# A change to a kernel

A Trainium2 kernel in raw Bass. Each change is traced through the code before it is run; then its result is given, and at the end why.

## The inputs

From the reference program:

~~~python
D_MODEL = 1024
BATCH = 1
SEQ = 512
DEPTH = 2
GRID_W = 64
CTX_LEN = 256
HEAD_DIM = 64
NA_HEADS = 4
NA_WIN_R = 8
NA_WIN_C = 16
NA_QCB = 16
NA_BAND = 32
FNET_GROUPS = 4
FNET_GROUP_DIM = 64
SWA_HEADS = 4
SWA_KV_HEADS = 2
SWA_WINDOW = 128
SWA_BLOCK = 128
HGRN_HEADS = 4
HGRN_DK = 64
HGRN_DV = 64
HGRN_CHUNK = 64
ROPE_THETA = 10000.0
EPS = 1e-6
W_A = NA_HEADS * HEAD_DIM
W_B = FNET_GROUPS * FNET_GROUP_DIM
W_C = SWA_HEADS * HEAD_DIM
W_C_KV = SWA_KV_HEADS * HEAD_DIM
W_DK = HGRN_HEADS * HGRN_DK
W_DV = HGRN_HEADS * HGRN_DV
D_MIX = W_A + W_B + W_C + W_DV
IN_SPLITS = (W_A, W_A, W_A, W_B, W_C, W_C_KV, W_C_KV, W_DK, W_DK, W_DK, W_DV, W_DV)
D_IN = sum(IN_SPLITS)
D_FF = -(-8 * D_MODEL // (3 * 256)) * 256
kernel_name = "hybrid_natten_fnet_swa_hgrn2_dit"
F32 = jnp.float32
_drawn_inputs = setup_inputs
def setup_inputs(seed: int = 0) -> dict:
    key = jax.random.key(seed)
    ks = jax.random.split(key, 20)
    nrm = lambda k, shape, s: jax.random.normal(k, shape, F32) * s
    return {
        'x': nrm(ks[0], (BATCH, SEQ, D_MODEL), 1.0),
        'c': nrm(ks[1], (BATCH, D_MODEL), 1.0),
        'ctx': nrm(ks[2], (BATCH, CTX_LEN, D_MODEL), 1.0),
        'c_ctx': nrm(ks[3], (D_MODEL,), 1.0),
        'w_ada': nrm(ks[4], (DEPTH, D_MODEL, 6 * D_MODEL), 0.5 * D_MODEL ** -0.5),
        'b_ada': nrm(ks[5], (DEPTH, 6 * D_MODEL), 0.02),
        'g_pre_mix': 1.0 + nrm(ks[6], (DEPTH, D_MODEL), 0.1),
        'g_post_mix': 1.0 + nrm(ks[7], (DEPTH, D_MODEL), 0.1),
        'g_pre_ffn': 1.0 + nrm(ks[8], (DEPTH, D_MODEL), 0.1),
        'g_post_ffn': 1.0 + nrm(ks[9], (DEPTH, D_MODEL), 0.1),
        'w_in': nrm(ks[10], (DEPTH, D_MODEL, D_IN), D_MODEL ** -0.5),
        'w_out': nrm(ks[11], (DEPTH, D_MIX, D_MODEL), D_MIX ** -0.5),
        'na_rpb': nrm(ks[12], (DEPTH, NA_HEADS, 2 * NA_WIN_R - 1, 2 * NA_WIN_C - 1), 0.2),
        'w_fnet': nrm(ks[13], (DEPTH, W_B, W_B), W_B ** -0.5),
        'swa_sink': nrm(ks[14], (DEPTH, SWA_HEADS), 1.0),
        'hgrn_lb_logits': nrm(ks[15], (2, DEPTH, W_DK), 1.0),
        'hgrn_norm_g': 1.0 + nrm(ks[16], (DEPTH, W_DV), 0.1),
        'w_ffn_in': nrm(ks[17], (DEPTH, D_MODEL, 2 * D_FF), D_MODEL ** -0.5),
        'w_ffn_out': nrm(ks[18], (DEPTH, D_FF, D_MODEL), D_FF ** -0.5),
    }
def setup_inputs(seed=0):
    import zlib
    import numpy as np
    out = dict(_drawn_inputs(seed))
    spreads = {}
    factors = {'na_rpb': 8.0, 'swa_sink': 8.0, 'hgrn_lb_logits': 3.341}
    for name, (base, spread) in spreads.items():
        noise = np.random.default_rng([zlib.crc32(name.encode()), seed]).standard_normal(out[name].shape)
        drawn = base * np.exp(spread * noise) if base else spread * noise
        out[name] = __import__('jax').numpy.asarray(drawn.astype(out[name].dtype))
    for name, factor in factors.items():
        out[name] = (out[name] * factor).astype(out[name].dtype)
    return out
~~~

## The kernel

This version passes the check below. Parts that the changes do not touch are left out, as marked.

~~~python
from contextlib import ExitStack
import numpy as np
import concourse.bass as bass
from concourse import mybir
from concourse.alu_op_type import AluOpType as ALU
ACT = mybir.ActivationFunctionType
AX_X = mybir.AxisListType.X
F32 = mybir.dt.float32
F32R = mybir.dt.float32r
U8 = mybir.dt.uint8
P = 128
D = 1024
NC = D // P
LAT, CTX = 512, 256
TOK = LAT + CTX
DEPTH = 2
DFF = 2816
GRID_W, ROWS = 64, LAT // 64
# ... lines 19 to 23 left out
N_PROJ, N_PROJ_CTX = 22, 12
# ... lines 25 to 28 left out
FFN_CHUNKS = (8, 8, 6)
RING = 3
N_OUT = NC
SH1, SC1, GT1, SH2, SC2, GT2 = (NC * i for i in range(6))
N_ADA = 6 * NC
ADA_FIRST = (SC1 + NC) // 2
G_PRE_MIX, G_POST_MIX, G_PRE_FFN, G_POST_FFN = range(4)
RPB_W = 64
RPB_PAD = 16
BAND = 32
BAND0 = (0, 8, 24, 32)
LEVELS = 7
ROOT_TABLES = "natural_log_exp_and_others"
# ... lines 42 to 47 stand in the diff
    g += N_PROJ // 2
    at["wout"] = g
    g += N_OUT // 2
    for p, kc in enumerate(FFN_CHUNKS):
# ... lines 52 to 57 left out
N_PAIRS = tile_counts(DEPTH - 1)["end"]
# ... lines 59 to 80 left out
def pieces(T):
    return ((0, HALF, 0), (HALF, TOK, 512)) if T == TOK else ((0, LAT, 0),)
def product_of(bank, T):
    return bank[:].rearrange("p (b t) -> p b t", b=2)[:, :, 0:HALF] if T == TOK else bank[:, 0:LAT]
def as_product(row, T):
    return row.rearrange("p (b t) -> p b t", b=2) if T == TOK else row
def attention_plan(kind, layer):
    return [(True, t) for t in range(4)] + ([(False, t) for t in range(2)] if layer < DEPTH - 1 else [])
def hybrid_kernel(nc, xT, cvec, wstream, adaT, badaT, gT, rpb, wf, sink, lbT, hgT, dftL, dftC, dftD, rotm,
                  rope, swamask, namask, lvmask, sqc, out):
    with ExitStack() as ctx:
        def sem(name):
            return ctx.enter_context(nc.semaphore(name))
# ... lines 94 to 98 left out
        def at(name, shape, dt, base, off=0):
            return nc.alloc_sbuf_tensor_at(name, shape, dt, offset=base + off)
        CH = TOK * 4
# ... lines 102 to 106 left out
        h_hi = at("h_hi", [P, NC, TOK], F32R, r_h)
        h_lo = at("h_lo", [P, NC, TOK], F32R, r_h, NC * CH)
        u_t = at("u_t", [P, N_PROJ, TOK], F32, r_big)
        u_at = r_big
        hid_hi = at("hid_hi", [P, 8, TOK], F32R, r_big)
        hid_lo = at("hid_lo", [P, 8, TOK], F32R, r_big, 8 * CH)
        sq = at("sq", [P, 2, TOK], F32, r_big, 16 * CH)
        tmp = at("tmp", [P, 2, TOK], F32, r_big, 18 * CH)
        lnms = at("lnms", [P, TOK], F32, r_big, 20 * CH)
        rstd = at("rstd", [P, TOK], F32, r_big, 21 * CH)
        f_t = at("f_t", [P, NC, TOK], F32, r_f)
# ... lines 118 to 130 left out
        ones, ident, blockones = consts[:, 0], consts[:, 1], consts[:, 2]
# ... lines 132 to 135 left out
        col_sh = small("col_sh", [P, NC, 2])
        col_sc = small("col_sc", [P, NC, 2])
        col_gs = small("col_gs", [P, NC, 2])
        col_gg = small("col_gg", [P, NC, 2])
        eps_c = small("eps_c", [P, 1])
# ... lines 141 to 148 left out
        nb = small("nb", [P, 3, 2])
# ... lines 150 to 189 left out
        psum = ctx.enter_context(nc.psum_tensor("psum", [P, 4096], F32))
        ps = [psum[:, 1024 * i:1024 * i + 1024] for i in range(4)]
# ... lines 192 to 195 left out
        w_hi_done, w_lo_done = sem("w_hi_done"), sem("w_lo_done")
        blk_done = sem("block_product_done")
        bank_free = [sem(f"block_bank_free{u}") for u in range(2)]
        hid_hi_done, hid_lo_done = sem("hid_hi_done"), sem("hid_lo_done")
        ada_ld = [sem(f"ada_loaded{u}") for u in range(2)]
        ada_done, ada_copied = sem("ada_products_done"), sem("ada_copied")
# ... lines 202 to 204 left out
        s_out = sem("output_stored")
        consts_done = sem("small_consts_done")
        dve_chain, act_chain, pool_chain = sem("dve_chain"), sem("act_chain"), sem("pool_chain")
        sq_sum = sem("squares_summed")
        ada_0_ld = [sem(f"ada_first_loaded{k}") for k in range(ADA_FIRST)]
        ada_0_done = sem("ada_first_done")
        sq_ready, sq_used = sem("squares_ready"), sem("squares_used")
        rstd_ready = sem("rstd_ready")
# ... lines 213 to 218 stand in the diff
        at_ld, rope_ld = sem("swa_masks_loaded"), sem("rope_tables_loaded")
        na_ld = [sem(f"na_bias_loaded{u}") for u in range(2)]
        na_mask = sem("na_mask_loaded")
        na_bias, na_st = sem("na_bias_ready"), sem("na_block_staged")
        at_pre, at_pre_c = sem("attention_v_transposed"), sem("attention_v_copied")
# ... lines 224 to 242 left out
        TP = [tile_counts(l) for l in range(DEPTH)]
        full = [l < DEPTH - 1 for l in range(DEPTH)]
        width = [TOK if f else LAT for f in full]
        MIXERS = 3
        MIX_ORDER = (6, 7, 0, 1, 4, 5, 2, 3)
# ... lines 248 to 283 left out
        LEVEL_AT = [0, 0] + [TOK - (TOK >> i) for i in range(1, LEVELS)]
        def tile_source(k):
            for l in range(DEPTH):
                b = k - 2 * TP[l]["proj"]
# ... lines 288 to 293 stand in the diff
        @block.sync
        def _(sp):
            for v in range(2):
                sp.dma_start(c_b[:, v], bass.AP(cvec.tensor, v * D, [[0, P], [1, D]])).then_inc(s_cin, 16)
# ... lines 298 to 308 left out
            def bias_table(l, cb):
                if cb >= 2:
                    sp.wait_ge(na_bias, 4 * l + cb - 1)
                for rq in range(ROWS):
                    off = (l * 15 + 7 - rq) * 4 * RPB_W + BAND0[cb] - 16 * cb + RPB_PAD
                    src = bass.AP(rpb.tensor, off, [[1, 16], [RPB_W, 4 * ROWS], [1, BAND]])
                    dst = na_r[16 * rq:16 * rq + 16, cb % 2].rearrange("p (n c) -> p n c", c=BAND)
# ... lines 316 to 325 left out
            first = RING
            for l in range(DEPTH):
# ... lines 328 to 331 left out
                sp.wait_ge(blk_done, first_out)
                sp.dma_start(sw_m[:], swamask).then_inc(at_ld, 16)
                for cb in range(2, 4):
                    bias_table(l, cb)
# ... lines 336 to 345 stand in the diff
                for q in range(p0, p0 + n):
                    for u in range(2):
                        pool.wait_ge(ada_done, 4 * q + (2 * u - 1))
                        pool.dma_start(ada_w[:, u], adaT[2 * ADA_ORDER[q] + (2 * ADA_FIRST + u)]).then_inc(ada_ld[u], 16)
            chain = [0]
            def link(ins):
# ... lines 352 to 366 stand in the diff
                half = xT.rearrange("(k c p) t -> k p c t", k=2, p=P)[k]
                pool.dma_start(x[:, NC // 2 * k:NC // 2 * (k + 1)], half).then_inc(x_ld[k], 16)
# ... lines 369 to 375 left out
            for l in range(DEPTH):
# ... lines 377 to 407 left out
                pool.wait_ge(mix_done, MIXERS * l + 3)
                tp, T = TP[l], width[l]
# ... lines 410 to 419 stand in the diff
            def link(ins):
                chain[0] += 1
                ins.then_inc(act_chain, 1)
                act.wait_ge(act_chain, chain[0])
            def split_hi(k):
                if k < N_TILES:
                    act.wait_ge(raw_ld[k % RING], 16 * (k // RING + 1))
# ... lines 427 to 433 stand in the diff
                    act.activation(as_product(dst[:, b0 + b, 0:T], T), product_of(ps[b % 2], T), ACT.Copy)\
                       .then_inc(bank_free[b % 2], 1)
            def project(l, b):
# ... lines 437 to 448 stand in the diff
                    for k in range(NC):
                        if k == NC // 2 and b < N_PROJ - 2:
                            split_hi(g0 + b + 2)
                        for _ in range(STEPS[l][b][k]):
                            next(steps)
                    project(l, b)
                    if b >= N_PROJ - 2:
                        split_hi(g0 + b + 2)
                    if PROJ_ORDER[b] == GD + 1:
                        act.preload_act_table_set(ROOT_TABLES)
            def recurrence(l):
# ... lines 460 to 489 left out
                for p in range(2):
                    act.wait_ge(hg_a[p], 8 * l + 8)
                    act.wait_ge(hg_m[p], 7 * l + 7)
                    for diag in range(2):
                        for g in range(2):
                            r, at0 = slice(64 * g, 64 * g + 64), 64 * (g if diag else 1 - g)
                            src = hd[p][r] if diag else ps[2 + p][r, :].rearrange("p (h t) -> p h t", h=2)
# ... lines 497 to 512 left out
                for p in range(2):
                    act.wait_ge(hg_ms[p], l + 1)
                    link(act.activation(hms[:, 0:T], ps[2 + p][:, 0:T], ACT.Ln, bias=eps_c[:, 0:1], scale=1.0 / HD))
                    link(act.activation(hkt[p][:, 1, 0:T], hms[:, 0:T], ACT.Exp, scale=-0.5))
                    act.sem_inc(hg_rs[p], 1)
                    yield
# ... lines 519 to 533 stand in the diff
                    act.activation(hid_hi[:, i, 0:T], tmp[:, 1, 0:T], ACT.Copy).then_inc(hid_hi_done, 1)
            nsq, nn = [0], [0]
            def mean_square(src, T, ready):
                for c in range(NC):
                    ready(c)
                    if nsq[0] >= 2:
                        act.wait_ge(sq_used, nsq[0] - 1)
                    act.activation(sq[:, c % 2, 0:T], src[:, c, 0:T], ACT.Square).then_inc(sq_ready, 1)
                    nsq[0] += 1
                inverse_root(T)
            def inverse_root(T):
# ... lines 545 to 554 stand in the diff
                    for lo, hi, v in STREAMS[:2 if T == TOK else 1]:
                        act.wait_ge(scaled, nn[0] + 1)
                        nn[0] += 1
                        act.activation(h_hi[:, c, lo:hi], tmp[:, c % 2, lo:hi], ACT.Identity,
                                       bias=col_sh[:, c, v:v + 1]).then_inc(hhi_ready, 1)
            def attention(l):
# ... lines 561 to 564 left out
                for s in range(U + 2):
# ... lines 566 to 572 left out
                    if s < U:
                        n = key_count(*tiles[s // 2])
                        last = KEYS + (s >= s_swa)
# ... lines 576 to 591 left out
            for l in range(DEPTH):
                tp, T = TP[l], width[l]
                if l == 0:
                    act.wait_ge(s_in, 16 * 6)
                    act.wait_ge(consts_done, 1)
# ... lines 597 to 604 stand in the diff
                    act.wait_ge(fn_a, sum(width[:l]) // P + j + 1)
                    act.activation(fn_ab[:, j], ps[j % 2][:, 0:512], ACT.Copy).then_inc(fn_abe, 1)
# ... lines 607 to 637 stand in the diff
                    pe.wait_ge(bank_free[u], g0 + 1)
                for n, k in enumerate(order):
                    ready(n)
                    for u in range(2):
# ... lines 642 to 661 stand in the diff
                        mm = passes(2 * g0 + b, k, h_hi, h_lo, block_width(l, PROJ_ORDER[b]), k == 0, k == NC - 1)
                        if k == NC - 1:
                            mm.then_inc(blk_done, 1)
                        for _ in range(STEPS[l][b][k]):
                            next(steps)
            nsq = [0]
            def mean_square(T):
                for c in range(NC):
                    pe.wait_ge(sq_ready, nsq[0] + 1)
                    for lo, hi, _ in STREAMS[:2 if T == TOK else 1]:
                        mm = pe.matmul(ps[2][:, lo:hi], ones, sq[:, c % 2, lo:hi], start=c == 0, stop=c == NC - 1)
# ... lines 673 to 686 stand in the diff
                done = sum(width[:l]) // P
# ... lines 688 to 740 left out
            def attention(l):
# ... lines 742 to 744 left out
                def scores(s):
                    kind, lat, i = tiles[s // 2]
                    L = local_keys(kind)
# ... lines 748 to 899 left out
            hh = [0]
            def chunks_split(parts):
                base = hh[0]
                hh[0] += NC * parts
                return lambda k: pe.wait_ge(hlo_ready, base + (k + 1) * parts)
            for l in range(DEPTH):
# ... lines 906 to 927 stand in the diff
            def link(ins):
                chain[0] += 1
                ins.then_inc(dve_chain, 1)
                dve.wait_ge(dve_chain, chain[0])
            def split_lo(k):
                if k < N_TILES:
                    dve.wait_ge(w_hi_done, k + 1)
                    dve.tensor_tensor(w_lo[:, k % RING].rearrange("p c n -> p (c n)"), raw[:, k % RING],
                                      w_hi[:, k % RING].rearrange("p c n -> p (c n)").bitcast(F32), ALU.subtract)\
                       .then_inc(w_lo_done, 1)
            def ada_pair(q):
                l, ql = (ADA_ORDER[q] + ADA_FIRST) // (N_ADA // 2), (ADA_ORDER[q] + ADA_FIRST) % (N_ADA // 2)
                dve.wait_ge(ada_copied, q + 1)
                for u in range(2):
                    dve.wait_ge(ada_ld[u], 16 * q + 16)
                    for v in range(2):
                        dve.wait_ge(ada_done, 4 * q + (2 * u + v + 1))
                        dve.tensor_tensor_reduce(ps[3][:], ada_w[:, u], c_b[:, v], 1.0, 0.0, ALU.mult, ALU.add,
                                                 ada_t[:, u, v:v + 1]).then_inc(ada_done, 1)
# ... lines 947 to 968 stand in the diff
                    dve.wait_ge(hid_hi_done, i + (q0 + 1))
                    dve.tensor_tensor(as_product(tmp[:, 1, 0:T], T), as_product(tmp[:, 0, 0:T], T), product_of(ps[1], T),
                                      ALU.mult).then_inc(bank_free[1], 1)
                    split_lo(k + 3)
# ... lines 973 to 980 stand in the diff
            def gain(l, which):
                return gcol[:, l, which].unsqueeze(2).to_broadcast([P, NC, 2])
            nrs, nhi, nlo, nm, nx = [0], [0], [0], [0], [0]
            def pre_norm(l, sh, sc, g, T):
# ... lines 985 to 989 left out
                st = STREAMS[:2 if T == TOK else 1]
                for c in range(NC + 1):
# ... lines 992 to 997 left out
                    if c:
                        for lo, hi, v in st:
                            nhi[0] += 1
                            nlo[0] += 1
                            dve.wait_ge(hhi_ready, nhi[0])
                            dve.scalar_tensor_tensor(h_lo[:, c - 1, lo:hi], tmp[:, (c - 1) % 2, lo:hi],
# ... lines 1004 to 1027 stand in the diff
                dve.wait_ge(na_ld[cb % 2], 16 * ROWS * (2 * l + cb // 2 + 1))
                for h in range(4):
# ... lines 1030 to 1032 left out
                    ins = dve.scalar_tensor_tensor(v, r, 1.0 / SCALE, m, ALU.mult, ALU.add)
# ... lines 1034 to 1137 left out
            def level_masks():
                dve.wait_ge(hg_ld, 16)
                for g in range(2):
                    r, t = slice(64 * g, 64 * g + 64), slice(64 * g, 64 * g + 64)
                    dve.tensor_tensor(hmask[r], hmask_f[r, 0:LEVELS - 1, t], hmask_f[r, LEVELS:2 * LEVELS - 1, t], ALU.add)\
                       .then_inc(hg_mc, 1)
                link(dve.tensor_tensor(ident64[:], ident[:, 0:64], ident[:, 64:128], ALU.add))
                dve.wait_ge(hg_mc, 2)
# ... lines 1146 to 1152 stand in the diff
                    level_masks()
                steps = recurrence(l)
                for b in range(N_ALONE, N_PROJ):
                    for k in range(NC):
                        if k == NC // 2:
                            split_lo(2 * g0 + b + 2)
                        for _ in range(STEPS[l][b][k]):
                            next(steps)
            def recurrence(l):
# ... lines 1162 to 1185 left out
                for p in range(2):
# ... lines 1187 to 1195 left out
                    for d in range(2):
                        ins = dve.tensor_tensor(hq[p][:, 1 - d, 0:T], u_t[:, QD + p, 0:T],
# ... lines 1198 to 1259 left out
            def gate_bounds():
# ... lines 1261 to 1263 left out
                for j in range(2):
                    ins = dve.tensor_tensor(lbt[:, j], lbc[:, :, j], lb[:], ALU.subtract)
# ... lines 1266 to 1283 left out
            for u in range(2):
                dve.wait_ge(w_hi_done, u + 1)
                dve.tensor_tensor(w_lo[:, u].rearrange("p c n -> p (c n)"), raw[:, u],
                                  w_hi[:, u].rearrange("p c n -> p (c n)").bitcast(F32), ALU.subtract)\
                   .then_inc(w_lo_done, 1)
            dve.wait_ge(s_in, 16 * 6)
            for k in range(2):
                dve.wait_ge(x_ld[k], 16)
# ... lines 1292 to 1301 stand in the diff
                for u in range(2):
                    dve.wait_ge(bank_free[u], tp["wout"] + 1)
                attention(l)
                for n, c in enumerate(MIX_ORDER):
# ... lines 1306 to 1308 left out
                    nlo[0] += 1
                    dve.wait_ge(hhi_ready, nhi[0])
                    dve.tensor_tensor(h_lo[:, c, 0:T], f_t[:, c, 0:T], h_hi[:, c, 0:T].bitcast(F32),
# ... lines 1312 to 1331 stand in the diff
    t[:, :w.shape[0] // P] = w.reshape(-1, P, P).transpose(1, 0, 2)
    return t.reshape(P, NC * P)
def _weight_stream(w_in, w_out, w_ffn_in, w_ffn_out):
    tiles = []
    swa = np.r_[0:64, 128:192, 64:128, 192:256] + 8 * P
    cols = [range(P * b, P * b + P) for b in (2, 3, 4, 5, 10, 11, 14, 15, 16, 17, 18, 19, 0, 1, 6, 7)]
# ... lines 1338 to 1342 left out
        for kc in FFN_CHUNKS:
# ... lines 1344 to 1359 left out
    first = d % 32 < 16
# ... lines 1361 to 1412 left out
~~~

## The check

Each version is built for the chip and then run in the instruction-level simulator with its race detector on. The run must end, and the outputs must be finite and agree with the reference within bounds. A version can fail by a data race, a semaphore race, a deadlock, NaN or inf, wrong values, a read of memory that it has not written, or a refusal by the build. The simulator fills memory that was never written with NaN and refuses most reads of bytes that still belong to an earlier tile.

## Change 1, to the kernel above

~~~diff
--- before.py
+++ after.py
@@ -42,6 +42,9 @@
 KEYS = 640
 STREAMS = ((0, LAT, 0), (LAT, TOK, 1))
 HALF = TOK // 2
+TAIL, HEAD = 3, 3
+def norm_parts(T):
+    return ((LAT, TOK, 1, 512), (0, LAT, 0, 0)) if T == TOK else ((0, T // 2, 0, 0), (T // 2, T, 0, 512))
 def tile_counts(layer):
     g = layer * 49
     at = {"proj": g}
@@ -213,6 +216,7 @@
         scaled = sem("scaled_ready")
         hhi_ready, hlo_ready = sem("h_hi_ready"), sem("h_lo_ready")
         x_upd, pn_m = sem("x_updated"), sem("post_norm_scaled")
+        tail_done, tail_free = sem("tail_first_part_done"), sem("tail_first_part_free")
         mix_done = sem("mixer_done")
         fn_ld, fn_a, fn_abe = sem("fnet_loaded"), sem("fnet_channels"), sem("fnet_channels_copied")
         fn_t, fn_te, fn_o = sem("fnet_tokens"), sem("fnet_tokens_copied"), sem("fnet_out")
@@ -288,6 +292,10 @@
                 if 0 <= b < N_PROJ:
                     return k - b + PROJ_ORDER[b]
             return k
+        def tail_bank(j):
+            return ps[(1, 0, 3)[j]]
+        def head_bank(j):
+            return ps[3] if j == HEAD - 1 else ps[j % 2]
         STEPS = [steps_after(l) for l in range(DEPTH)]
         def first_units(k):
             return ada_0[0][:, 2 * k:2 * k + 2] if k < 6 else ada_0[1][:, 2 * k - 12:2 * k - 10]
@@ -336,10 +344,11 @@
                 first = first_out + RING
             stream(first, N_TILES)
             outT = out.rearrange("(c p) t -> p c t", p=P)
-            for c in range(0, NC, 2):
-                sp.wait_ge(x_upd, 2 * DEPTH * NC - NC + c + 2)
-                sp.dma_start(outT[:, c:c + 2], x[:, c:c + 2, 0:LAT]).then_inc(s_out, 16)
-            sp.wait_ge(s_out, 16 * NC // 2)
+            for p, (lo, hi, _, _) in enumerate(norm_parts(LAT)):
+                for c in range(0, NC, 2):
+                    sp.wait_ge(x_upd, 2 * NC * (2 * DEPTH - 1) + NC * p + c + 2)
+                    sp.dma_start(outT[:, c:c + 2, lo:hi], x[:, c:c + 2, lo:hi]).then_inc(s_out, 16)
+            sp.wait_ge(s_out, 16 * NC)
         @block.gpsimd
         def _(pool):
             def ada_loads(p0, n):
@@ -352,15 +361,25 @@
                 chain[0] += 1
                 ins.then_inc(pool_chain, 1)
                 pool.wait_ge(pool_chain, chain[0])
+            def square(b, lo, hi):
+                f = f_t[:, b, lo:hi]
+                link(pool.tensor_tensor(sq[:, 1 if b == 0 else 0, lo:hi], f, f, ALU.mult))
+                if b:
+                    link(pool.tensor_tensor(sq[:, 1, lo:hi], sq[:, 1, lo:hi], sq[:, 0, lo:hi], ALU.add))
             def squares(g0, b0, n, T):
-                for b in range(b0, min(b0 + n, N_OUT - 1)):
+                for b in range(b0, min(b0 + n, N_OUT - TAIL)):
                     pool.wait_ge(bank_free[b % 2], g0 + b // 2 + 2)
-                    f = f_t[:, b, 0:T]
-                    link(pool.tensor_tensor(sq[:, 1 if b == 0 else 0, 0:T], f, f, ALU.mult))
-                    if b:
-                        link(pool.tensor_tensor(sq[:, 1, 0:T], sq[:, 1, 0:T], sq[:, 0, 0:T], ALU.add))
-                    if b == N_OUT - 2:
-                        pool.sem_inc(sq_sum, 1)
+                    square(b, 0, T)
+            def tail_squares(g0, T, nb):
+                for p, (lo, hi, _, _) in enumerate(norm_parts(T)):
+                    for j in range(TAIL - 1):
+                        b = N_OUT - TAIL + j
+                        if p == 0:
+                            pool.wait_ge(tail_free, TAIL * nb + j + 1)
+                        else:
+                            pool.wait_ge(bank_free[b % 2], g0 + b // 2 + 2)
+                        square(b, lo, hi)
+                    pool.sem_inc(sq_sum, 1)
             pool.dma_start(consts[:], sqc.rearrange("k p n -> p k n")).then_inc(s_in, 16)
             pool.wait_ge(ada_0_ld[0], 16)
             for k in range(2):
@@ -410,10 +429,13 @@
                 if l == 0:
                     ada_loads(11, 1)
                     squares(tp["wout"], 0, N_OUT, T)
+                    tail_squares(tp["wout"], T, 2 * l)
                     ada_loads(12, 28)
                 else:
                     squares(tp["wout"], 0, N_OUT, T)
+                    tail_squares(tp["wout"], T, 2 * l)
                 squares(tp["out", len(FFN_CHUNKS) - 1], 0, N_OUT, T)
+                tail_squares(tp["out", len(FFN_CHUNKS) - 1], T, 2 * l + 1)
         @block.scalar
         def _(act):
             chain = [0]
@@ -427,7 +449,7 @@
                     act.activation(w_hi[:, k % RING].rearrange("p c n -> p (c n)"), raw[:, k % RING], ACT.Copy)\
                        .then_inc(w_hi_done, 1)
             def copy_phase(g0, n, dst, b0, T):
-                for b in range(2 * n):
+                for b in range(n):
                     k = 2 * g0 + b
                     split_hi(k + 2)
                     act.wait_ge(blk_done, k + 1)
@@ -437,12 +459,13 @@
                 blk = PROJ_ORDER[b]
                 T = block_width(l, blk)
                 act.wait_ge(blk_done, 2 * TP[l]["proj"] + b + 1)
-                act.activation(as_product(u_t[:, blk, 0:T], T), product_of(ps[b % 2], T),
+                act.activation(as_product(u_t[:, blk, 0:T], T), product_of(head_bank(b) if l else ps[b % 2], T),
                                ACT.Silu if blk >= QD else ACT.Copy).then_inc(bank_free[b % 2], 1)
             def projections(l):
                 g0 = 2 * TP[l]["proj"]
                 for b in range(N_ALONE):
-                    split_hi(g0 + b + 2)
+                    if l == 0 or b + 2 >= HEAD:
+                        split_hi(g0 + b + 2)
                     project(l, b)
                 steps = recurrence(l)
                 for b in range(N_ALONE, N_PROJ):
@@ -519,15 +542,16 @@
                 for _ in range(7):
                     yield
             def splits_only(g0, n):
-                for b in range(2 * n):
+                for b in range(n):
                     split_hi(2 * g0 + b + 2)
-            def ffn_in(g0, n, T):
+            def ffn_in(g0, n, T, head):
                 for i in range(n):
                     k = 2 * (g0 + i)
-                    split_hi(k + 2)
+                    if i or not head:
+                        split_hi(k + 2)
                     act.wait_ge(blk_done, k + 1)
                     act.wait_ge(bank_free[1], i + (g0 + 1))
-                    act.activation(as_product(tmp[:, 0, 0:T], T), product_of(ps[0], T), ACT.Silu)\
+                    act.activation(as_product(tmp[:, 0, 0:T], T), product_of(head_bank(2 * i) if head else ps[0], T), ACT.Silu)\
                        .then_inc(bank_free[0], 1)
                     split_hi(k + 3)
                     act.wait_ge(bank_free[1], i + (g0 + 2))
@@ -545,10 +569,66 @@
                 act.wait_ge(sq_used, nsq[0])
                 link(act.activation(lnms[:, 0:T], ps[2][:, 0:T], ACT.Ln, bias=eps_c[:, 0:1], scale=1.0 / D))
                 act.activation(rstd[:, 0:T], lnms[:, 0:T], ACT.Exp, scale=-0.5).then_inc(rstd_ready, 1)
-            def late_mean_square(T):
-                act.activation(lnms[:, 0:T], f_t[:, NC - 1, 0:T], ACT.Square).then_inc(sq_ready, 1)
-                nsq[0] += 1
-                inverse_root(T)
+            def part_root(part):
+                lo, hi, _, at0 = part
+                act.wait_ge(sq_used, nsq[0])
+                link(act.activation(lnms[:, lo:hi], ps[2][:, at0:at0 + hi - lo], ACT.Ln, bias=eps_c[:, 0:1], scale=1.0 / D))
+                act.activation(rstd[:, lo:hi], lnms[:, lo:hi], ACT.Exp, scale=-0.5).then_inc(rstd_ready, 1)
+            def norm_by_parts(g0, T, nb, evict, pre):
+                parts = norm_parts(T)
+                end = g0 + N_OUT // 2 + 1
+                def copied(p, j):
+                    if not evict:
+                        return
+                    b = N_OUT - TAIL + j
+                    lo, hi, _, at0 = parts[p]
+                    if p == 0:
+                        act.wait_ge(tail_done, TAIL * nb + j + 1)
+                    else:
+                        act.wait_ge(blk_done, 2 * g0 + b + 1)
+                    act.activation(f_t[:, b, lo:hi], tail_bank(j)[:, at0:at0 + hi - lo], ACT.Copy)\
+                       .then_inc(bank_free[b % 2] if p else tail_free, 1)
+                def post_root(p):
+                    lo, hi, _, _ = parts[p]
+                    if p == 0:
+                        act.wait_ge(tail_free, TAIL * nb + TAIL)
+                    else:
+                        for u in range(2):
+                            act.wait_ge(bank_free[u], end)
+                    act.activation(lnms[:, lo:hi], f_t[:, NC - 1, lo:hi], ACT.Square).then_inc(sq_ready, 1)
+                    nsq[0] += 1
+                    part_root(parts[p])
+                def pre_root(p):
+                    lo, hi, _, _ = parts[p]
+                    for c in range(NC if pre else 0):
+                        act.wait_ge(x_upd, 2 * NC * nb + NC * p + c + 1)
+                        act.wait_ge(sq_used, nsq[0] - 1)
+                        act.activation(sq[:, c % 2, lo:hi], x[:, c, lo:hi], ACT.Square).then_inc(sq_ready, 1)
+                        nsq[0] += 1
+                    if pre:
+                        part_root(parts[p])
+                def normed_hi(p, c0, c1):
+                    lo, hi, v, _ = parts[p]
+                    for c in range(c0, c1 if pre else c0):
+                        act.wait_ge(scaled, nn[0] + 1)
+                        nn[0] += 1
+                        act.activation(h_hi[:, c, lo:hi], tmp[:, c % 2, lo:hi], ACT.Identity,
+                                       bias=col_sh[:, c, v:v + 1]).then_inc(hhi_ready, 1)
+                for j in range(TAIL):
+                    copied(0, j)
+                post_root(0)
+                pre_root(0)
+                copied(1, 0)
+                split_hi(2 * (g0 + N_OUT // 2))
+                normed_hi(0, 0, NC // 2)
+                copied(1, 1)
+                normed_hi(0, NC // 2, NC)
+                split_hi(2 * (g0 + N_OUT // 2) + 1)
+                copied(1, 2)
+                post_root(1)
+                split_hi(2 * (g0 + N_OUT // 2) + 2)
+                pre_root(1)
+                normed_hi(1, 0, NC)
             def pre_norm(T, ready):
                 mean_square(x, T, ready)
                 for c in range(NC):
@@ -597,8 +677,6 @@
                     pre_norm(TOK, lambda c: act.wait_ge(x_ld[2 * c // NC], 16))
                     act.wait_ge(consts_done, 2)
                     act.activation(lbt[:], lbt[:], ACT.Exp).then_inc(consts_done, 1)
-                else:
-                    pre_norm(TOK, lambda c: act.wait_ge(x_upd, 2 * l * NC - NC + c + 1))
                 projections(l)
                 attention(l)
                 for j in range(T // P):
@@ -607,31 +685,76 @@
                 for n, c in enumerate(MIX_ORDER):
                     act.wait_ge(mix_done, MIXERS * l + (2 if n < NC - 2 else 3))
                     act.activation(h_hi[:, c, 0:T], f_t[:, c, 0:T], ACT.Copy).then_inc(hhi_ready, 1)
-                copy_phase(tp["wout"], N_OUT // 2, f_t, 0, T)
-                act.wait_ge(bank_free[0], tp["wout"] + N_OUT // 2 + 1)
-                act.wait_ge(bank_free[1], tp["wout"] + N_OUT // 2 + 1)
-                late_mean_square(T)
-                pre_norm(T, lambda c: act.wait_ge(x_upd, 2 * l * NC + c + 1))
+                copy_phase(tp["wout"], N_OUT - TAIL, f_t, 0, T)
+                split_hi(2 * tp["wout"] + N_OUT - 1)
+                norm_by_parts(tp["wout"], T, 2 * l, True, True)
                 for p, kc in enumerate(FFN_CHUNKS):
-                    ffn_in(tp["in", p], kc, T)
+                    ffn_in(tp["in", p], kc, T, p == 0)
                     if p == len(FFN_CHUNKS) - 1:
                         act.preload_act_table_set(ROOT_TABLES)
                     if p == 0:
-                        copy_phase(tp["out", p], N_OUT // 2, f_t, 0, T)
+                        copy_phase(tp["out", p], N_OUT, f_t, 0, T)
                     else:
-                        splits_only(tp["out", p], N_OUT // 2)
-                act.wait_ge(bank_free[0], tp["end"] + 1)
-                act.wait_ge(bank_free[1], tp["end"] + 1)
-                late_mean_square(T)
+                        splits_only(tp["out", p], N_OUT if p < len(FFN_CHUNKS) - 1 else N_OUT - TAIL + 1)
+                norm_by_parts(tp["out", len(FFN_CHUNKS) - 1], T, 2 * l + 1, False, full[l])
         @block.tensor
         def _(pe):
             def passes(tile, k, rhs_hi, rhs_lo, T, begin, end):
-                u, slot = tile % 2, tile % RING
+                return passes_into(ps[tile % 2], tile, k, rhs_hi, rhs_lo, pieces(T), begin, end)
+            def passes_into(bank, tile, k, rhs_hi, rhs_lo, tokens, begin, end):
+                slot = tile % RING
                 for w, r, first, last in ((w_hi, rhs_hi, begin, False), (w_hi, rhs_lo, False, False),
                                           (w_lo, rhs_hi, False, end)):
-                    for lo, hi, at in pieces(T):
-                        mm = pe.matmul(ps[u][:, at:at + hi - lo], w[:, slot, k], r[:, k, lo:hi], start=first, stop=last)
+                    for lo, hi, at in tokens:
+                        mm = pe.matmul(bank[:, at:at + hi - lo], w[:, slot, k], r[:, k, lo:hi], start=first, stop=last)
                 return mm
+            def head_pieces(T, p):
+                if T == TOK:
+                    return ((0, HALF, 0), (HALF, LAT, 512)) if p else ((LAT, TOK, 512 + LAT - HALF),)
+                lo, hi, _, _ = norm_parts(T)[p]
+                return ((lo, hi, lo),)
+            def tail(g0, rhs_hi, rhs_lo, kc, T, nb, pre):
+                parts = norm_parts(T)
+                for p, (lo, hi, _, at0) in enumerate(parts):
+                    for j in range(TAIL):
+                        b = N_OUT - TAIL + j
+                        if p == 0:
+                            pe.wait_ge(w_lo_done, 2 * g0 + b + 1)
+                            if j < 2:
+                                pe.wait_ge(bank_free[b % 2], b // 2 + (g0 + 1))
+                            elif nb < 2:
+                                pe.wait_ge(ada_copied, (13, 41)[nb])
+                        else:
+                            pe.wait_ge(tail_free, TAIL * nb + j + 1)
+                        for k in range(kc):
+                            mm = passes_into(tail_bank(j), 2 * g0 + b, k, rhs_hi, rhs_lo, ((lo, hi, at0),), k == 0, k == kc - 1)
+                            if k == kc - 1:
+                                mm.then_inc(blk_done if p else tail_done, 1)
+                            if p and j == 0 and k == 2:
+                                late_mean_square(parts[0])
+                            if p and j == 1 and pre:
+                                part_mean_square(parts[0], NC * k // kc, NC * (k + 1) // kc)
+            def head(g0, T, nb):
+                parts = norm_parts(T)
+                base = hh[0]
+                hh[0] += 2 * NC
+                for j in range(HEAD):
+                    pe.wait_ge(w_lo_done, 2 * g0 + j + 1)
+                    for k in range(NC):
+                        if j == 0:
+                            pe.wait_ge(hlo_ready, base + k + 1)
+                        passes_into(head_bank(j), 2 * g0 + j, k, h_hi, h_lo, head_pieces(T, 0), k == 0, k == NC - 1)
+                        if j == 0 and k == 3:
+                            late_mean_square(parts[1])
+                part_mean_square(parts[1], 0, NC)
+                for u in range(2):
+                    pe.wait_ge(bank_free[u], g0 + 1)
+                for k in range(NC):
+                    pe.wait_ge(hlo_ready, base + NC + k + 1)
+                    for j in range(HEAD):
+                        mm = passes_into(head_bank(j), 2 * g0 + j, k, h_hi, h_lo, head_pieces(T, 1), k == 0, k == NC - 1)
+                        if k == NC - 1:
+                            mm.then_inc(blk_done, 1)
             def side_by_side(g0, rhs_hi, rhs_lo, kc, T, ready, order):
                 for u in range(2):
                     pe.wait_ge(w_lo_done, 2 * g0 + u + 1)
@@ -642,20 +765,23 @@
                         mm = passes(2 * g0 + u, k, rhs_hi, rhs_lo, T, n == 0, n == kc - 1)
                         if n == kc - 1:
                             mm.then_inc(blk_done, 1)
-            def product_phase(g0, n, rhs_hi, rhs_lo, kc, T, ready=None, order=range(NC)):
+            def product_phase(g0, n, rhs_hi, rhs_lo, kc, T, ready=None, order=range(NC), first=0):
                 if ready:
                     side_by_side(g0, rhs_hi, rhs_lo, kc, T, ready, order[:kc])
-                for b in range(2 if ready else 0, 2 * n):
+                for b in range(2 if ready else first, n):
                     pe.wait_ge(w_lo_done, 2 * g0 + b + 1)
                     pe.wait_ge(bank_free[b % 2], b // 2 + (g0 + 1))
                     for k in range(kc):
                         mm = passes(2 * g0 + b, k, rhs_hi, rhs_lo, T, k == 0, k == kc - 1)
                     mm.then_inc(blk_done, 1)
-            def projections(l, ready):
+            def projections(l):
                 g0 = TP[l]["proj"]
-                side_by_side(g0, h_hi, h_lo, NC, TOK, ready, range(NC))
+                if l:
+                    head(g0, TOK, 2 * l - 1)
+                else:
+                    side_by_side(g0, h_hi, h_lo, NC, TOK, chunks_split(2), range(NC))
                 steps = recurrence(l)
-                for b in range(2, N_PROJ):
+                for b in range(HEAD if l else 2, N_PROJ):
                     pe.wait_ge(w_lo_done, 2 * g0 + b + 1)
                     pe.wait_ge(bank_free[b % 2], b // 2 + (g0 + 1))
                     for k in range(NC):
@@ -673,14 +799,21 @@
                     mm.then_inc(sq_used, 1)
                     nsq[0] += 1
             late = [0]
-            def late_mean_square(T):
+            def late_mean_square(part):
+                lo, hi, _, at0 = part
                 late[0] += 1
                 for j, (ready, count, src) in enumerate(((sq_sum, late[0], sq[:, 1]), (sq_ready, nsq[0] + 1, lnms))):
                     pe.wait_ge(ready, count)
-                    for lo, hi, _ in STREAMS[:2 if T == TOK else 1]:
-                        mm = pe.matmul(ps[2][:, lo:hi], ones, src[:, lo:hi], start=j == 0, stop=j == 1)
+                    mm = pe.matmul(ps[2][:, at0:at0 + hi - lo], ones, src[:, lo:hi], start=j == 0, stop=j == 1)
                 mm.then_inc(sq_used, 1)
                 nsq[0] += 1
+            def part_mean_square(part, c0, c1):
+                lo, hi, _, at0 = part
+                for c in range(c0, c1):
+                    pe.wait_ge(sq_ready, nsq[0] + 1)
+                    pe.matmul(ps[2][:, at0:at0 + hi - lo], ones, sq[:, c % 2, lo:hi], start=c == 0,
+                              stop=c == NC - 1).then_inc(sq_used, 1)
+                    nsq[0] += 1
             def fourier(l):
                 T = width[l]
                 pe.wait_ge(fn_ld, 64 * (l + 1))
@@ -906,22 +1039,22 @@
                 tp, T = TP[l], width[l]
                 if l == 0:
                     pe.wait_ge(s_in, 16 * 6)
-                mean_square(TOK)
-                projections(l, chunks_split(2))
+                    mean_square(TOK)
+                projections(l)
                 for u in range(2):
                     pe.wait_ge(bank_free[u], tp["wout"] + 1)
                 attention(l)
                 fourier(l)
-                product_phase(tp["wout"], N_OUT // 2, h_hi, h_lo, NC, T, chunks_split(1), MIX_ORDER)
-                late_mean_square(T)
-                mean_square(T)
-                ready = chunks_split(2 if full[l] else 1)
+                product_phase(tp["wout"], N_OUT - TAIL, h_hi, h_lo, NC, T, chunks_split(1), MIX_ORDER)
+                tail(tp["wout"], h_hi, h_lo, NC, T, 2 * l, True)
+                head(tp["in", 0], T, 2 * l)
                 for p, kc in enumerate(FFN_CHUNKS):
                     done = l * 22 + sum(FFN_CHUNKS[:p])
-                    product_phase(tp["in", p], kc, h_hi, h_lo, NC, T, None if p else ready)
-                    product_phase(tp["out", p], N_OUT // 2, hid_hi, hid_lo, kc, T,
+                    last = p == len(FFN_CHUNKS) - 1
+                    product_phase(tp["in", p], 2 * kc, h_hi, h_lo, NC, T, first=0 if p else HEAD)
+                    product_phase(tp["out", p], N_OUT - TAIL if last else N_OUT, hid_hi, hid_lo, kc, T,
                                   lambda k: pe.wait_ge(hid_lo_done, done + k + 2))
-                late_mean_square(T)
+                tail(tp["out", len(FFN_CHUNKS) - 1], hid_hi, hid_lo, FFN_CHUNKS[-1], T, 2 * l + 1, full[l])
         @block.vector
         def _(dve):
             chain = [0]
@@ -947,22 +1080,25 @@
                 dve.wait_ge(ada_done, 4 * q + 5)
                 dst = ada_c[l][:].rearrange("p n v -> p (n v)")[:, 4 * ql:4 * ql + 4]
                 dve.tensor_copy(dst, ada_t[:].rearrange("p u v -> p (u v)")).then_inc(ada_copied, 1)
-            def lo_phase(g0, n, ada=(0, 0), add=False, T=TOK):
+            def lo_phase(g0, n, ada=(0, 0), add=False, T=TOK, tail=0):
                 for i in range(n):
                     for u in range(2):
                         k = 2 * (g0 + i) + u
+                        if 2 * i + u > 2 * n - tail:
+                            continue
                         split_lo(k + 2)
-                        if add:
+                        if add and 2 * i + u < 2 * n - tail:
                             dve.wait_ge(blk_done, k + 1)
                             dst = f_t[:, 2 * i + u, 0:T]
                             dve.tensor_tensor(as_product(dst, T), as_product(dst, T), product_of(ps[u], T), ALU.add)\
                                .then_inc(bank_free[u], 1)
                     if i < ada[1]:
                         ada_pair(i + ada[0])
-            def ffn_in(g0, q0, n, T, ada):
+            def ffn_in(g0, q0, n, T, ada, head):
                 for i in range(n):
                     k = 2 * (g0 + i)
-                    split_lo(k + 2)
+                    if i or not head:
+                        split_lo(k + 2)
                     dve.wait_ge(blk_done, k + 2)
                     dve.wait_ge(bank_free[0], i + (g0 + 2))
                     dve.wait_ge(hid_lo_done, i + (q0 + 1))
@@ -973,8 +1109,8 @@
                     dve.wait_ge(hid_hi_done, i + (q0 + 2))
                     dve.tensor_tensor(hid_lo[:, i, 0:T], tmp[:, 1, 0:T], hid_hi[:, i, 0:T].bitcast(F32),
                                       ALU.subtract).then_inc(hid_lo_done, 1)
-                    if i < ada[1]:
-                        ada_pair(i + ada[0])
+                    if head <= i < head + ada[1]:
+                        ada_pair(i - head + ada[0])
             def cols(l, chunk0, dst):
                 b = bada[:, l, chunk0:chunk0 + NC].unsqueeze(2).to_broadcast([P, NC, 2])
                 link(dve.tensor_tensor(dst[:], ada_c[l][:, chunk0:chunk0 + NC], b, ALU.add))
@@ -1004,24 +1140,85 @@
                                                      col_sh[:, c - 1, v:v + 1], h_hi[:, c - 1, lo:hi].bitcast(F32),
                                                      ALU.add, ALU.subtract).then_inc(hlo_ready, 1)
                 dve.wait_ge(hlo_ready, nlo[0])
-            def post_norm(l, gt, g, T):
-                cols(l, gt, col_gg)
-                link(dve.tensor_tensor(col_gg[:], col_gg[:], gain(l, g), ALU.mult))
-                nrs[0] += 1
-                dve.wait_ge(rstd_ready, nrs[0])
-                st = STREAMS[:2 if T == TOK else 1]
-                for c in range(NC + 1):
-                    if c < NC:
-                        for lo, hi, v in st:
+            def norm_by_parts(l, gt, g_post, sh, sc, g_pre, T, g0, nb, add, pre):
+                parts = norm_parts(T)
+                def added(p, j):
+                    if not add:
+                        return
+                    b = N_OUT - TAIL + j
+                    lo, hi, _, at0 = parts[p]
+                    if p == 0:
+                        dve.wait_ge(tail_done, TAIL * nb + j + 1)
+                    else:
+                        dve.wait_ge(blk_done, 2 * g0 + b + 1)
+                    dst = f_t[:, b, lo:hi]
+                    dve.tensor_tensor(dst, dst, tail_bank(j)[:, at0:at0 + hi - lo], ALU.add)\
+                       .then_inc(bank_free[b % 2] if p else tail_free, 1)
+                def root():
+                    nrs[0] += 1
+                    dve.wait_ge(rstd_ready, nrs[0])
+                def post(p, c0, c1):
+                    lo, hi, v, _ = parts[p]
+                    for c in range(c0, c1 + 1):
+                        if c < c1:
                             dve.scalar_tensor_tensor(f_t[:, c, lo:hi], f_t[:, c, lo:hi], col_gg[:, c, v:v + 1],
                                                      rstd[:, lo:hi], ALU.mult, ALU.mult).then_inc(pn_m, 1)
-                    if c:
-                        dve.wait_ge(pn_m, nm[0] + c * len(st))
-                        dve.tensor_tensor(x[:, c - 1, 0:T], x[:, c - 1, 0:T], f_t[:, c - 1, 0:T], ALU.add)\
-                           .then_inc(x_upd, 1)
-                nm[0] += NC * len(st)
-                nx[0] += NC
+                        if c > c0:
+                            dve.wait_ge(pn_m, nm[0] + 1)
+                            nm[0] += 1
+                            dve.tensor_tensor(x[:, c - 1, lo:hi], x[:, c - 1, lo:hi], f_t[:, c - 1, lo:hi], ALU.add)\
+                               .then_inc(x_upd, 1)
+                    nx[0] += c1 - c0
+                def normed(p, c0, c1):
+                    lo, hi, v, _ = parts[p]
+                    for c in range(c0, c1 + 1):
+                        if c >= 2:
+                            dve.wait_ge(hlo_ready, nlo[0])
+                        if c < c1:
+                            dve.scalar_tensor_tensor(tmp[:, c % 2, lo:hi], x[:, c, lo:hi], col_gs[:, c, v:v + 1],
+                                                     rstd[:, lo:hi], ALU.mult, ALU.mult).then_inc(scaled, 1)
+                        if c > c0:
+                            nhi[0] += 1
+                            nlo[0] += 1
+                            dve.wait_ge(hhi_ready, nhi[0])
+                            dve.scalar_tensor_tensor(h_lo[:, c - 1, lo:hi], tmp[:, (c - 1) % 2, lo:hi],
+                                                     col_sh[:, c - 1, v:v + 1], h_hi[:, c - 1, lo:hi].bitcast(F32),
+                                                     ALU.add, ALU.subtract).then_inc(hlo_ready, 1)
+                    dve.wait_ge(hlo_ready, nlo[0])
+                nxt = 2 * (g0 + N_OUT // 2)
+                cols(l, gt, col_gg)
+                link(dve.tensor_tensor(col_gg[:], col_gg[:], gain(l, g_post), ALU.mult))
+                if pre is not None:
+                    cols(pre, sh, col_sh)
+                    cols(pre, sc, col_sc)
+                    link(dve.scalar_tensor_tensor(col_gs[:], col_sc[:], 1.0, gain(pre, g_pre), ALU.add, ALU.mult))
+                for j in range(TAIL):
+                    added(0, j)
+                root()
+                post(0, 0, NC)
                 dve.wait_ge(x_upd, nx[0])
+                added(1, 0)
+                if pre is None:
+                    added(1, 1)
+                    added(1, 2)
+                    root()
+                    post(1, 0, NC)
+                    dve.wait_ge(x_upd, nx[0])
+                    return
+                root()
+                normed(0, 0, NC // 2)
+                split_lo(nxt)
+                added(1, 1)
+                normed(0, NC // 2, NC)
+                split_lo(nxt + 1)
+                added(1, 2)
+                root()
+                post(1, 0, 2)
+                split_lo(nxt + 2)
+                post(1, 2, NC)
+                dve.wait_ge(x_upd, nx[0])
+                root()
+                normed(1, 0, NC)
             def band_bias(l, cb):
                 if cb >= 2:
                     dve.wait_ge(at_m, 2 * (unit0["na", l] + 2 * (cb - 1)))
@@ -1146,7 +1343,8 @@
             def projections(l):
                 g0 = TP[l]["proj"]
                 for b in range(N_ALONE):
-                    split_lo(2 * g0 + b + 2)
+                    if l == 0 or b + 2 >= HEAD:
+                        split_lo(2 * g0 + b + 2)
                     if l == 0 and b < N_ALONE - 1:
                         ada_pair(b + 1)
                 if l == 0:
@@ -1292,10 +1490,8 @@
             dve.wait_ge(ada_0_done, 4 * ADA_FIRST)
             for l in range(DEPTH):
                 tp, T = TP[l], width[l]
-                if l:
-                    dve.wait_ge(ada_copied, 41)
-                pre_norm(l, SH1, SC1, G_PRE_MIX, TOK)
                 if l == 0:
+                    pre_norm(l, SH1, SC1, G_PRE_MIX, TOK)
                     ada_pair(0)
                     gate_bounds()
                 projections(l)
@@ -1312,20 +1508,24 @@
                                       ALU.subtract).then_inc(hlo_ready, 1)
                 for i in range(N_OUT // 2):
                     for u in range(2):
-                        split_lo(2 * tp["wout"] + 2 * i + u + 2)
+                        if 2 * i + u <= N_OUT - TAIL:
+                            split_lo(2 * tp["wout"] + 2 * i + u + 2)
                     if l == 0 and i < 2:
                         ada_pair(10 + i)
                 if l == 0:
                     dve.wait_ge(ada_copied, 13)
                     dve.wait_ge(x_back, 32)
-                post_norm(l, GT1, G_POST_MIX, T)
-                pre_norm(l, SH2, SC2, G_PRE_FFN, T)
+                norm_by_parts(l, GT1, G_POST_MIX, SH2, SC2, G_PRE_FFN, T, tp["wout"], 2 * l, False, l)
                 for p, kc in enumerate(FFN_CHUNKS):
-                    a = (12 + 12 * p, kc if p < 2 else 4) if l == 0 else (0, 0)
-                    ffn_in(tp["in", p], l * 22 + sum(FFN_CHUNKS[:p]), kc, T, a)
-                    a = (20 + 12 * p, N_OUT // 2) if l == 0 and p < 2 else (0, 0)
-                    lo_phase(tp["out", p], N_OUT // 2, ada=a, add=p > 0, T=T)
-                post_norm(l, GT2, G_POST_FFN, T)
+                    a = ((12, 7), (23, 8), (35, 5))[p] if l == 0 else (0, 0)
+                    ffn_in(tp["in", p], l * 22 + sum(FFN_CHUNKS[:p]), kc, T, a, p == 0)
+                    last = p == len(FFN_CHUNKS) - 1
+                    a = (19 + 12 * p, N_OUT // 2) if l == 0 and not last else (0, 0)
+                    lo_phase(tp["out", p], N_OUT // 2, ada=a, add=p > 0, T=T, tail=TAIL if last else 0)
+                if l == 0:
+                    dve.wait_ge(ada_copied, 41)
+                norm_by_parts(l, GT2, G_POST_FFN, SH1, SC1, G_PRE_MIX, T, tp["out", len(FFN_CHUNKS) - 1], 2 * l + 1, True,
+                              l + 1 if full[l] else None)
 ORDER = ((4, 5, 0, 1, 2, 3), (5, 4, 3, 2, 1, 0))
 def _tile(w):
     t = np.zeros((P, NC, P), w.dtype)
~~~

### Trace

1. Hunks in order.
 - Constants: `TAIL, HEAD = 3, 3`, and `norm_parts`. It gives (512,768,1,512),(0,512,0,0) for T=768 and (0,256,0,0),(256,512,0,512) for T=512.
 - Semaphores: `tail_done`, `tail_free`. Banks: `tail_bank` gives ps[1], ps[0], ps[3]; `head_bank` gives ps[0], ps[1], ps[3].
 - SP: output stored by part, counts on `x_upd` and `s_out`.
 - Pool: `square`, `squares` up to tile 4, `tail_squares` for tiles 5 and 6 by part, `sq_sum` twice per norm.
 - ACT: `copy_phase`, `splits_only` and `ffn_in` counts; `part_root`, `norm_by_parts`; `pre_norm` removed for l=1.
 - PE: `passes_into`, `head_pieces`, `tail`, `head`, `late_mean_square(part)`, `part_mean_square`, and new calls.
 - DVE: `lo_phase` tail argument, `ffn_in` head argument, `norm_by_parts`, ADA pair renumbering, main loop.

2. PSUM geometry. Each ps[i] is 1024 fp32, two banks. For T=768 tail part 0 writes columns 512:768 (second bank) and part 1 writes 0:512 (first). `head_pieces(TOK, 0)` is (512,768,640), columns 640:896, second bank. Head part 0 starts before the `bank_free` waits; can it hit unread tail data? Part 1 of the tail sits in the other bank. Part 0 was read before `pe.wait_ge(tail_free, TAIL * nb + j + 1)` passed for j=0,1,2. Closed. For T=512, tail part 1 is at 512:768 and head part 0 at 0:256, again a different bank.

3. Do head groups in one bank destroy each other? For T=768, part 0 fills 640:896 completely, then part 1 starts 512:640 in that bank. The Trainium skill's PSUM page says a first matmul clears bits and not data, so a finished group keeps its values. The LAT case, 0:256 then 256:512, is the same.

4. ps[3] against ADA scratch. `ada_pair` writes ps[3] on DVE. At nb=0 PE waits `ada_copied` 13, which is pair 11. At nb=1 it waits 41, which is pair 39. Pairs run 12..18 (seven), 19..22, 23..30, 31..34, 35..39, so 40 pairs plus the initial increment make 41. In `ffn_in` with head, pairs begin at i=1, after DVE has waited `bank_free[0]` >= g0+3, the ACT read of tile 2 in ps[3]. No overlap.

5. Bank counts after the head. Tile 3 waits `bank_free[1]` >= g0+2, tile 1 read from ps[1]. Tile 4 waits `bank_free[0]` >= g0+3, tiles 0 and 2 read. Both hold. `project` reads `head_bank(b) if l`. The width of tile 2 at l=1 depends on `PROJ_ORDER` and `block_width`, whose lines are left out.

6. Ring of three weights. `split_hi(nxt)` needs tile nxt-3 finished. With `evict` false ACT has no `blk_done` wait there; the guard would be in `stream`, whose lines are left out. As for progress: tile nxt-3 ends at tail part 1, j=0, which needs only `late_mean_square(parts[0])`. ACT's Square for that is issued before `split_hi(nxt)`, so nothing circular appears.

7. sq columns. Pool sums part 1 in sq columns 0:512 while ACT's `pre_root(0)` writes columns 512:768. At T=512 the halves are 256:512 and 0:256. ACT begins its part-0 squares only after `part_root` has waited for the PE that read the pool's part-0 sum. Disjoint or ordered.

8. h tokens. At nb=0 ACT writes `h_hi` tokens 512:768 while PE tail part 1 reads 0:512. The part-0 readers ended before `tail_done`. The part-1 rewrite comes after `copied(1, 2)` waited `blk_done`. Ordered.

9. Counts of `hlo_ready`: each norm gives 16, and `head` takes `hh[0] += 2 * NC`. The mix takes 8. Consistent. `x_upd`: 16 per norm, three norms give 48, and SP waits 48+8p+c+2. Consistent, provided DVE reaches the last norm's second part.

10. Squares handshake, norm by norm. ACT `post_root(p)` makes one `sq_ready`, adds one to `nsq`, and `part_root` waits `sq_used` >= nsq. PE must answer each with one `late_mean_square`. For nb=0: part 0 in `tail` (`if p and j == 0 and k == 2: late_mean_square(parts[0])`), pre part 0 (8) in `tail` at j=1, part 1 in `head` (`if j == 0 and k == 3: late_mean_square(parts[1])`), then `part_mean_square(parts[1], 0, NC)` in `head`. ACT 18, PE 18.

11. nb=1: the tail has kc=6; ranges 8k//6 to 8(k+1)//6 cover 0..8. The head is called from `projections(1)`. Again 18 and 18. nb=2: tail with pre True, then `head(tp["in", 0], T, 2 * l)`. 18 and 18.

12. nb=3, the last norm: which PE code answers part 1? `full[1]` is False, so `tail(..., 2 * l + 1, full[l])` runs with pre False. It issues `late_mean_square(parts[0])` at part 1, j=0, k=2. Its j=1 branch is skipped. The function ends after the loops with no further mean square. The loop over l ends there, and the next printed line is `@block.vector`. There is no later `head`, which is the only place that handles `parts[1]`. The removed code had `late_mean_square(T)` at that point for the whole width.

13. Could a surplus of `sq_used` let ACT through? PE adds one per chunk in `mean_square` and `part_mean_square` and one per late call. Before nb=3 both sides stand at 8+18·3 = 62. In nb=3 ACT's first root needs 63 and PE gives 63. `post_root(1)` adds to 64 and runs `act.wait_ge(sq_used, nsq[0])` with 64. The printed code has no other increment; the recurrence's roots use `hg_ms` and `hg_rs`. So ACT waits for ever.

14. Consequence: `rstd_ready` never gets its last increment, so DVE stops at the second `root()` in the `pre is None` branch. `x_upd` stays at 56. SP has stored the first halves (48+2 … 48+8) and then waits for 58. PE and Pool finish; ACT, DVE and SP do not.

15. Weighing. The missing `late_mean_square(parts[1])` for the last norm is certain on every schedule. The remaining doubts (tile 2's width, the ring guard in `stream`) rest on unseen lines, and the printed accesses before the end are ordered. The forecast is a hang near the end of the kernel.

Verdict before the run: it deadlocks (chance of passing: 3 in 100).

### Result

The version deadlocked.

~~~text
DeadlockException: Deadlock detected!
simulate(): machine quiescent with 19 timeline(s) still parked — deadlock:
  core 0 I-16084: parked on SemWait { wait: SyncWait { sync_type: semaphore, id: 137, ant_name: Some("rstd_ready"), wait_mode: sem_ge_imm, wait_value: Some(15), wait_reg: None }, receive_overhead_ns: 7 }
  core 0 I-16117: parked on SemWait { wait: SyncWait { sync_type: semaphore, id: 97, ant_name: Some("barrier_Pool_Activation_PE_DVE_SP_release"), wait_mode: sem_ge_imm, wait_value: Some(1), wait_reg: None }, receive_overhead_ns: 12 }
[cut]
~~~

## Trying a fix

Steps 12 to 14 found it. The message's `rstd_ready` wait for 15 is DVE's second `root()` at nb=3: 1 + 3·4 + 2. The list is cut after I-16117. PE must supply the last part-1 sum after `tail`; the other three norms get theirs in `head`.

~~~diff
--- before.py
+++ after.py
@@ -1056,4 +1056,6 @@
                                   lambda k: pe.wait_ge(hid_lo_done, done + k + 2))
                 tail(tp["out", len(FFN_CHUNKS) - 1], hid_hi, hid_lo, FFN_CHUNKS[-1], T, 2 * l + 1, full[l])
+                if not full[l]:
+                    late_mean_square(norm_parts(T)[1])
         @block.vector
         def _(dve):
~~~

The new call waits for `sq_sum` 8, which `tail_squares` reaches, and raises `sq_used` to 64, so ACT can give `rstd_ready` 15. It writes 512:768 of `ps[2]`, another bank than part 0. Neither wait needs later PE work, so no cycle arises. What remains is a race or wrong values that the hang hid, such as the width of tile 2 at l=1, which rests on left-out lines. Chance of passing: 85 in 100.

The patched version passed the check.

The run confirms that the product for part 1 was the missing one and that the hang hid no second failure that the check finds; the patched version was not run on a chip. The patch cures the fault: the sum of squares of tokens 256 to 511 is computed, not merely signalled, by one product that waits for `sq_sum` and a second that also waits for `sq_ready`. It takes back no part of the change. The printed code shows no other place to mend. No run tested the other hunks alone.

## Why change 1 failed

The deciding rule comes from the code: a wait whose increment is never issued does not end. The hang guide in the Trainium skill lists unsatisfiable semaphore waits as a cause, so a chip would hang too (not run). Before the change, `late_mean_square(T)` after the last output product answered for the whole width and needed no following phase.

The trace in hindsight. The forecast was right, and steps 12 and 13 decided it. Recounted, steps 10 and 11 (18 against 18) and 14 (56, then 58) hold.

Step 6 is false in "needs only `late_mean_square(parts[0])`": tail part 1, j=0 also waits `tail_free` at `TAIL * nb + j + 1`, and the late product waits `sq_sum`. Those are supplied, so its finding stands.

Step 9 is false in "each norm gives 16" for `hlo_ready` at nb=3: there `pre` is None, so DVE returns before `normed` and gives none. No `head` follows to wait for them, so its "Consistent" stands.

Steps 5 and 6 left tile 2's width and the ring guard in `stream` to left-out lines. The patched version passed with both unchanged, which settles them for the simulator only.

To carry over. When a whole-width handshake is split into parts and the answer to the second part is moved into the following phase's routine, count waits and increments for the last call, where no following phase exists.
